# A change to a kernel

A Trainium2 kernel in Tile. Each change is traced through the code before it is run; then its result is given, and at the end why.

## The inputs

From the reference program:

~~~python
D_MODEL = 1024
BATCH = 1
SEQ = 1024
DEPTH = 1
DEC_BATCH = 8
DEC_SEQ = 16
PAST_LEN = 1024
CHUNK = 64
N_PAST_CHUNKS = 8
BAND = (N_PAST_CHUNKS + 1) * CHUNK
HEAD_DIM = 64
ATT_W = D_MODEL // 2
N_HEADS = ATT_W // HEAD_DIM
CONV_CH = D_MODEL - ATT_W
N_CONV_GROUPS = CONV_CH // HEAD_DIM
MIX_W = ATT_W + CONV_CH
PROJ_W = 3 * ATT_W + 3 * CONV_CH
CONV_W = 3
REL_CLIP = 128
D_FF = ((8 * D_MODEL // 3 + 127) // 128) * 128
EPS = 1e-6
NEG_INF = -1e30
SCALE = HEAD_DIM ** -0.5
kernel_name = "hybrid_streaming_encoder_step"
_first_inputs = setup_inputs
_narrow_inputs = setup_inputs
~~~

The reference program's inputs, by name, type and shape:

~~~text
x_prompt: float32 [1, 1024, 1024]
x_sample: float32 [8, 16, 1024]
cache_attn_k: float32 [1, 8, 512, 8, 64]
cache_attn_v: float32 [1, 8, 512, 8, 64]
state_mix_conv: float32 [1, 8, 2, 512]
state_ffn_conv: float32 [1, 8, 2, 5632]
ln1: float32 [1, 1024]
w_in: float32 [1, 1024, 3072]
rel_table: float32 [1, 8, 257]
conv_w: float32 [1, 3, 512]
attn_g: float32 [1, 512]
conv_g: float32 [1, 512]
w_out: float32 [1, 1024, 1024]
ln2: float32 [1, 1024]
w_up: float32 [1, 1024, 5632]
fconv_w: float32 [1, 3, 5632]
fconv_b: float32 [1, 5632]
w_down: float32 [1, 2816, 1024]
final_norm: float32 [1024]
~~~

## The kernel

This version passes the check below. Parts that the changes do not touch are left out, as marked.

~~~python
from collections import deque
from contextlib import ExitStack
import numpy as np
import concourse.bass as bass
import concourse.tile as tile
from concourse import mybir
from concourse._compat import with_exitstack
F32 = mybir.dt.float32
R32 = mybir.dt.float32r
AF = mybir.ActivationFunctionType
ALU = mybir.AluOpType
P = 128
D = 1024
KT = 8
NB = 3
BT = 384
TOK = 1152
SEQ = 1024
NS = 8
TS = 16
NF = 22
PAIRS = 4
PAST = 512
NK = PAST + TS
EXT = 2 + SEQ + NS * (TS + 2)
CV = EXT - 2
EPS = 1e-6
NEG = -1e30
C_ID, C_ONE, C_IND, C_ST, C_SM, C_SC, C_END = 0, 128, 129, 161, 289, 293, 294
def ext_parts(t, b):
    if b < 2:
        return [((0, BT), t[:, 2 + b * BT : 2 + (b + 1) * BT])]
    smp = t[:, 2 + SEQ :].rearrange("p (s w) -> p s w", w=TS + 2)
    return [((0, 256), t[:, 2 + 768 : 2 + SEQ]), ((256, 384), smp[:, :, 2 : TS + 2])]
def conv_parts(t, b):
    if b < 2:
        return [((0, BT), t[:, b * BT : (b + 1) * BT])]
    smp = t[:, 2 + SEQ : 2 + SEQ + NS * (TS + 2)].rearrange("p (s w) -> p s w", w=TS + 2)
    return [((0, 256), t[:, 768:SEQ]), ((256, 384), smp[:, :, 0:TS])]
def like(ap, ref):
    if len(ref.shape) == 3:
        return ap.rearrange("p (s t) -> p s t", t=TS)
    return ap
@with_exitstack
def body(ctx: ExitStack, tc: tile.TileContext, A: dict):
    nc = tc.nc
    PSUM = bass.MemoryType.PSUM
    act, vec, pool, pe, sync = nc.scalar, nc.vector, nc.gpsimd, nc.tensor, nc.sync
    cp = ctx.enter_context(tc.tile_pool(name="cp", bufs=1))
    wp = ctx.enter_context(tc.tile_pool(name="wp", bufs=2))
    hp = ctx.enter_context(tc.tile_pool(name="hp", bufs=5))
    pa = ctx.enter_context(tc.tile_pool(name="pa", bufs=4, space=PSUM))
    dp = ctx.enter_context(tc.tile_pool(name="dp", bufs=1, space=bass.MemoryType.DRAM))
    x2d = [dp.tile([P, TOK], F32, name=f"x2d{c}", tag=f"x2d{c}") for c in range(KT)]
    cst = cp.tile([P, C_END], F32, name="cst")
    vecs = cp.tile([P, 36], F32, name="vecs")
    cw = cp.tile([P, 4, 3], F32, name="cw")
    chist = cp.tile([P, 4, NS, 2], F32, name="chist")
    cpst = cp.tile([P, 4, 2], F32, name="cpst")
    fw = cp.tile([P, 2 * NF, 4], F32, name="fw")
    RB = cp.tile([P, TOK], F32, name="RB")
    RT = cp.tile([P, 9], F32, name="RT")
    selr = cp.tile([P, P], R32, name="selr")
    ident = cst[:, C_ID : C_ID + P]
    selc = cst[:, C_SC : C_SC + 1]
    allone = cp.tile([P, P], F32, name="allone")
    pool.memset(allone, 1.0)
    ind = cst[:, C_IND : C_IND + 32]
    selt = [cst[:, C_ST + 64 * h : C_ST + 64 * h + 64] for h in range(2)]
    smask = cst[:, C_SM : C_SM + 4]
    ln1, ln2, fing = vecs[:, 0:8], vecs[:, 8:16], vecs[:, 16:24]
    again, cgain = vecs[:, 24:28], vecs[:, 28:32]
    def bank(name):
        return pa.tile([P, 512], F32, tag="a", name=name)
    def load_w(src, wh=None, wl=None):
        wr = wp.tile([P, 1024], F32, tag="wr", name="wr")
        sync.dma_start(wr, src)
        if wh is None:
            wh = wp.tile([P, 1024], R32, tag="wh", name="wh")
            wl = wp.tile([P, 1024], R32, tag="wl", name="wl")
        act.activation(wh, wr, AF.Copy)
        vec.tensor_tensor(wl, wr, wh.bitcast(F32), ALU.subtract)
        return wh, wl
    def mm3(ps, lh, ll, rh, rl, start, stop):
        pe.matmul(ps, lh, rh, start=start, stop=False)
        pe.matmul(ps, lh, rl, start=False, stop=False)
        pe.matmul(ps, ll, rh, start=False, stop=stop)
    def unit(w, H, L, b, ks=range(KT), ps=None):
        wh, wl = w
        ps = bank("pu")[:, :BT] if ps is None else ps
        for k in ks:
            c = slice(k * P, (k + 1) * P)
            bs = slice(b * BT, (b + 1) * BT)
            mm3(ps, wh[:, c], wl[:, c], H(k)[:, bs], L(k)[:, bs], k == 0, k == KT - 1)
        return ps
    def rsqrt(tp, ve, out, npart=P, tag="h", width=BT, bufs=4):
        r = tp.tile([P, width], F32, tag=tag, name="rsr", bufs=bufs)[:npart, : ve.shape[1]]
        t = tp.tile([P, width], F32, tag=tag, name="rst", bufs=bufs)[:npart, : ve.shape[1]]
        act.activation(r, ve, AF.Sqrt)
        vec.reciprocal(r, r)
        vec.tensor_tensor(t, r, r, ALU.mult)
        vec.scalar_tensor_tensor(t, t, -0.5, ve, ALU.mult, ALU.mult)
        vec.scalar_tensor_tensor(out, t, 1.5, r, ALU.add, ALU.mult)
    def rstd_of(tp, rows, weight, rt, bank):
        n = len(rows)
        ps = bank("rs")
        for t, row in enumerate(rows):
            pe.matmul(ps[:, t : t + 1], row, weight, start=True, stop=True)
        ve = tp.tile([P, 9], F32, tag="rv", name="ve", bufs=4)[:, :n]
        vec.tensor_scalar(ve, ps[:, :n], EPS, None, ALU.add)
        rsqrt(tp, ve, rt, tag="rv", width=9, bufs=4)
        for lo in range(0, n, 3):
            ps = bank("rb")
            for t in range(lo, lo + 3):
                d = tp.tile([P, P], F32, tag="s", name="rd", bufs=4)
                vec.tensor_scalar(d, allone, rt[:, t : t + 1], None, ALU.mult)
                pe.matmul(ps[:, (t - lo) * P : (t - lo + 1) * P], d, ident, start=True, stop=True)
            yield lo // 3, ps[:, :BT]
    def block_rstd(tp, part, sq, rt, bank):
        st = bank("st")
        for k in range(KT):
            c = slice(32 * (k % 4), 32 * (k % 4) + 32)
            pe.matmul(st[c, :BT], allone[:, :32], sq(k), start=k < 4, stop=k >= 4)
        act.activation(part, st[:, :BT], AF.Copy)
        rows = [part[:, t * P : (t + 1) * P] for t in range(3)]
        ((_, ps),) = rstd_of(tp, rows, selc, rt, bank)
        return ps
    XH = [hp.tile([P, 4, TOK], R32, tag="H", name=f"XH{i}") for i in range(2)]
    XL = [hp.tile([P, 4, TOK], R32, tag="H", name=f"XL{i}") for i in range(2)]
    def xh(k):
        return XH[k // 4][:, k % 4]
    def xl(k):
        return XL[k // 4][:, k % 4]
    AR = hp.tile([P, 4, TOK], F32, tag="H", name="AR")
    with ExitStack() as s2:
        p2a = s2.enter_context(tc.tile_pool(name="p2a", bufs=1))
        p2 = s2.enter_context(tc.tile_pool(name="p2", bufs=1))
        pst = s2.enter_context(tc.tile_pool(name="pst", bufs=1, space=PSUM))
        def big(dt=F32, name="t"):
            return p2.tile([P, EXT], dt, tag="t", name=name, bufs=3)
        def small(name, dt=F32):
            return p2.tile([P, BT], dt, tag="h", name=name, bufs=4)
        def scrap(name):
            return p2.tile([P, P], F32, tag="s", name=name, bufs=4)
        def half(name):
            return p2.tile([P, 9 * 256], F32, tag="V2", name=name, bufs=2)
        def load_x(b):
            xr = [p2a.tile([P, 2, BT], F32, tag="k4", name="xr", bufs=6) for _ in range(4)]
            for q in range(4):
                sync.dma_start(xr[q], A["x"][b, :, 2 * q : 2 * q + 2])
            return xr
        def split_x(b, xr):
            bs = slice(b * BT, (b + 1) * BT)
            for k in range(KT):
# ... lines 155 to 159 left out
            for q in range(4):
                act.activation(xr[q], xr[q], AF.Square)
        def rstd_x(b, xr):
            ps = block_rstd(p2, small("rp"), lambda k: xr[k // 2][:, k % 2], RT[:, 3 * b : 3 * b + 3], wide)
            vec.tensor_copy(RB[:, b * BT : (b + 1) * BT], ps)
        def wide(name):
            return pst.tile([P, 1024], F32, tag="T" if name == "rs" else "S", name=name)
        def group_norm(src, gain):
            st = bank("pg")
            for b in range(NB):
                sq = small("gsq")
                act.activation(sq, src[:, b * BT : (b + 1) * BT], AF.Square)
                pe.matmul(st[32 * b : 32 * b + 32, :BT], ind, sq, start=True, stop=True)
            ve = small("gve")
            vec.tensor_scalar(ve[:96], st[:96, :BT], EPS, None, ALU.add)
            y = small("gy")
            rsqrt(p2, ve[:96], y[:96], 96)
            yh, yl = small("yh", R32), small("yl", R32)
            act.activation(yh[:96], y[:96], AF.Copy)
            vec.tensor_tensor(yl[:96], y[:96], yh[:96].bitcast(F32), ALU.subtract)
            def rest():
                for b in range(NB):
                    ex = bank("pe")[:, :BT]
                    rs = slice(32 * b, 32 * b + 32)
                    pe.matmul(ex, selr[rs], yh[rs], start=True, stop=False)
                    pe.matmul(ex, selr[rs], yl[rs], start=False, stop=True)
                    v = src[:, b * BT : (b + 1) * BT]
                    vec.scalar_tensor_tensor(v, v, gain, ex, ALU.mult, ALU.mult)
            return rest
        VH = {}
        def v_tile(hf, w, tt):
            ps = bank("pv")[:, :256]
            for k in range(KT):
                wh, wl = w[k // 4]
                ks = slice((k % 4) * 256, (k % 4 + 1) * 256)
                xs = slice(tt * P, (tt + 1) * P)
                pe.matmul(ps, xh(k)[:, xs], wh[:, ks], start=k == 0, stop=False)
                pe.matmul(ps, xl(k)[:, xs], wh[:, ks], start=False, stop=False)
                pe.matmul(ps, xh(k)[:, xs], wl[:, ks], start=False, stop=k == KT - 1)
            act.activation(VH[hf][:, tt * 256 : (tt + 1) * 256], ps, AF.Copy, scale=RT[:, tt : tt + 1])
        def v_done(hf):
            v = VH[hf].rearrange("p (t c) -> p t c", t=9)
            pool.dma_start(A["vout"][:, :, hf * 256 : (hf + 1) * 256], v[:, 4:9])
            pool.tensor_copy(VS[:, hf * 256 : (hf + 1) * 256], v[:, 8])
        def v_half(hf):
            w = [load_w(A["wv"][hf, q]) for q in range(2)]
            VH[hf] = half(f"VH{hf}")
            for tt in range(9):
                v_tile(hf, w, tt)
                if tt == 8:
                    v_done(hf)
                yield
        NQ = p2.tile([P, PAIRS, P], F32, name="NQ")
        NKt = p2.tile([P, PAIRS, P], F32, name="NKt")
        VS = p2.tile([P, 512], F32, name="VS")
        QK = {}
        def q_block(w, QF, b, ps=None):
            ps = unit(w, xh, xl, b) if ps is None else ps
            bs = slice(b * BT, (b + 1) * BT)
            vec.scalar_tensor_tensor(QF[:, bs], ps, 0.125, RB[:, bs], ALU.mult, ALU.mult)
        def k_block(w, KF, b, ps=None):
            ps = unit(w, xh, xl, b) if ps is None else ps
            bs = slice(b * BT, (b + 1) * BT)
            vec.tensor_tensor(KF[:, bs], ps, RB[:, bs], ALU.mult)
        def qk_done(g, QF, KF):
            pool.dma_start(A["kout"][g], KF[:, 512:TOK])
            pool.tensor_copy(NQ[:, g], QF[:, SEQ:TOK])
            pool.tensor_copy(NKt[:, g], KF[:, SEQ:TOK])
            QK[g] = QF, KF
        def project_qk(g):
            wq = load_w(A["win"][g])
            QF = big(name="QF")
            for b in range(NB):
                q_block(wq, QF, b)
                yield
            wk = load_w(A["win"][4 + g])
            KF = big(name="KF")
            for b in range(NB):
                k_block(wk, KF, b)
                if b == NB - 1:
                    qk_done(g, QF, KF)
                yield
        def stacks(QF, KF, hd):
            own = slice(64 * hd, 64 * hd + 64)
            oth = slice(64 - 64 * hd, 128 - 64 * hd)
            QS, KH, KL = (p2a.tile([P, SEQ], R32, tag="k4", name=n, bufs=6) for n in ("QS", "KH", "KL"))
# ... lines 246 to 252 left out
        def load_bias(h):
            bt = p2a.tile([P, 640], F32, tag="P", name="bt", bufs=6)
            sync.dma_start(bt, A["tab"][h])
            pool.memset(bt[0:64, 576:640], NEG)
            pool.memset(bt[64:128, 0:64], NEG)
            return bt
        def softmax(S, bias, n, halves):
            SC = p2a.tile([P, 640], F32, tag="P", name="SC", bufs=6)
            nl = p2.tile([P, 2], F32, tag="nl", name="nl", bufs=4)
# ... lines 262 to 275 left out
        def prompt_front(i, st, bt):
            QS, KH, KL = st
            kt0 = max(0, i - 4)
            n = (i - kt0 + 1) * P
            S = pst.tile([P, 1024], F32, tag="S", name="S")
            q = QS[:, i * P : (i + 1) * P]
            parts = [(0, 0, n)] if n <= 512 else [(0, 0, 320), (512, 320, 320)]
            for dst, off, w in parts:
                ks = slice(kt0 * P + off, kt0 * P + off + w)
                pe.matmul(S[:, dst : dst + w], q, KH[:, ks], start=True, stop=False)
                pe.matmul(S[:, dst : dst + w], q, KL[:, ks], start=False, stop=True)
            SC, l = softmax(S, bt[:, 640 - n : 640], n, n > 512)
            pool.tensor_scalar(SC[:, :n], SC[:, :n], l, 0.0, ALU.mult, ALU.add)
            return SC, kt0, n // P
        def prompt_back(SC, n):
            T = pst.tile([P, 1024], F32, tag="T", name="T")
            for c in range(n):
                pe.transpose(T[:, c * P : (c + 1) * P], SC[:, c * P : (c + 1) * P], ident)
            act.activation(SC[:, : n * P], T[:, : n * P], AF.Copy)
        def prompt_pv(h, i, pt):
            O = bank("po")
# ... lines 297 to 310 left out
        def load_kc(g, j):
            KC = []
            for q in range(2):
                kc = p2a.tile([P, 2, NK], F32, tag="k4", name="KC", bufs=6)
                for s in range(2):
                    sync.dma_start(kc[:, s, :PAST], A["kc"][g, 4 * j + 2 * q + s])
                    t0 = (4 * j + 2 * q + s) * TS
                    pool.tensor_copy(kc[:, s, PAST:], NKt[:, g, t0 : t0 + TS])
                KC.append(kc)
            return KC
        def load_vc(g, j):
            VC = []
            for q in range(2):
                vc = p2a.tile([P, 2, 4, P], F32, tag="k4", name="VC", bufs=6)
                for s in range(2):
                    sync.dma_start(vc[:, s], A["vc"][g, 4 * j + 2 * q + s])
                VC.append(vc)
            return VC
        def load_sb(g):
            SB = p2a.tile([P, 640], F32, tag="P", name="SB", bufs=6)
            for s in range(4):
                for hd in range(2):
                    r0 = 32 * s + 16 * hd
                    sync.dma_start(SB[r0 : r0 + 16, :NK], A["tab"][2 * g + hd, 0:TS, :NK])
            return SB
        def sample_front(g, j, SB, KC):
# ... lines 337 to 340 left out
            for hd in range(2):
                rs = slice(64 * hd, 64 * hd + 64)
                pool.tensor_copy(
                    qb[rs, :, 16 * hd : 16 * hd + 16],
                    NQ[rs, g, j * 64 : j * 64 + 64].rearrange("p (s t) -> p s t", t=TS),
                )
            S = pst.tile([P, 1024], F32, tag="S", name="S")
# ... lines 348 to 360 left out
        def sample_t(SC, np_):
            T = pst.tile([P, 1024], F32, tag="T", name="T")
            for c in range(4):
                pe.transpose(T[:, c * P : (c + 1) * P], SC[:, c * P : (c + 1) * P], ident)
            pe.transpose(T[:, 512:640], np_.rearrange("p s t -> p (s t)"), ident)
            act.activation(SC, T[:, :640], AF.Copy)
        def sample_pv(g, j, PT, l, VC):
            O = bank("pso")
            for c in range(4):
                for s in range(4):
                    pe.matmul(
                        O[32 * s : 32 * s + 32, :P],
                        PT[:, c * P + 32 * s : c * P + 32 * s + 32],
                        VC[s // 2][:, s % 2, c],
                        start=c == 0,
                        stop=False,
                    )
            pe.matmul(O[:, :P], PT[:, 512:640], VS[:, g * P : (g + 1) * P], start=False, stop=True)
            om = scrap("om")
            vec.tensor_scalar(om, O[:, :P], l, None, ALU.mult)
            return om
        def sample_out(g, j, om):
            O2 = bank("pso2")
            for hd in range(2):
                rs = slice(64 * hd, 64 * hd + 64)
                pe.matmul(O2[rs, :64], om[:, rs], selt[hd], start=True, stop=True)
            act.activation(AR[:, g, SEQ + 64 * j : SEQ + 64 * j + 64], O2[:, :64], AF.Copy)
        ZH = {}
        def mixer(j):
            wc = load_w(A["win"][12 + j])
            cf = big(name="cf")
            for b in range(NB):
                ps = unit(wc, xh, xl, b)
                bs = slice(b * BT, (b + 1) * BT)
                vec.tensor_tensor(cf[:, bs], ps, RB[:, bs], ALU.mult)
                yield
            wu = load_w(A["win"][16 + j])
            ext = big(name="ext")
            pool.memset(ext[:, 0:2], 0.0)
            smp = ext[:, 2 + SEQ :].rearrange("p (s w) -> p s w", w=TS + 2)
            pool.tensor_copy(smp[:, :, 0:2], chist[:, j])
            for b in range(NB):
                ps = unit(wu, xh, xl, b)
                bs = slice(b * BT, (b + 1) * BT)
                hu = small("hu")
                vec.tensor_tensor(hu, ps, RB[:, bs], ALU.mult)
                for (lo, hi), dst in ext_parts(ext, b):
                    vec.tensor_tensor(dst, like(hu[:, lo:hi], dst), like(cf[:, b * BT + lo : b * BT + hi], dst), ALU.mult)
                yield
            pool.tensor_copy(cpst[:, j], ext[:, SEQ : SEQ + 2])
            pool.tensor_copy(chist[:, j], smp[:, :, TS : TS + 2])
            cv = big(name="cv")
            act.activation(cv[:, :CV], ext[:, 0:CV], AF.Copy, scale=cw[:, j, 0:1])
            for i in (1, 2):
                vec.scalar_tensor_tensor(cv[:, :CV], ext[:, i : i + CV], cw[:, j, i : i + 1], cv[:, :CV], ALU.mult, ALU.add)
            wb = load_w(A["win"][8 + j])
            if j % 2 == 0:
                ZH[j // 2] = half(f"ZH{j // 2}")
            z = ZH[j // 2][:, (j % 2) * TOK : (j % 2 + 1) * TOK]
            for b in range(NB):
                ps = unit(wb, xh, xl, b)
                bs = slice(b * BT, (b + 1) * BT)
                zb = small("zb")
                vec.tensor_tensor(zb, ps, RB[:, bs], ALU.mult)
                for (lo, hi), c in conv_parts(cv, b):
                    vec.tensor_tensor(like(z[:, b * BT + lo : b * BT + hi], c), like(zb[:, lo:hi], c), c, ALU.mult)
                yield
            defer(1, lambda: defer(3, group_norm(z, cgain[:, j : j + 1])))
        fillers, later = deque(), []
        def defer(n, f):
            later.append([n, f])
        def fill(n):
            while n > 0 and fillers:
                try:
                    next(fillers[0])
                except StopIteration:
                    fillers.popleft()
                    continue
                n -= 1
                for e in later:
                    e[0] -= 1
                for e in [e for e in later if e[0] <= 0]:
                    later.remove(e)
                    e[1]()
        def drain():
            while fillers:
                fill(1)
# ... lines 448 to 450 left out
        xr = load_x(0)
        wk = load_w(A["win"][4])
        split_x(0, xr)
        QF, KF = big(name="QF"), big(name="KF")
        for b in range(NB):
# ... lines 456 to 462 left out
            k_block(wk, KF, b, pk)
            xr = nxt
        qk_done(0, QF, KF)
        sel = scrap("sel")
        pool.dma_start(sel, A["sel"])
        vec.tensor_copy(selr, sel)
        pool.dma_start(cw, A["cw"])
        pool.dma_start(chist, A["chist"])
        pool.dma_start(fw, A["fw"])
        plan = [(v_half(0), 9, 4), (project_qk(1), 6, 14), (v_half(1), 9, 22), (project_qk(2), 6, 30), (project_qk(3), 6, 46)]
        fillers.extend(f for f, _, _ in plan)
        due, at, t0 = [0.0], 0, 0
        for _, n, t in plan:
            due += [at + n * (x + 1) / (t - t0) for x in range(t - t0)]
            at, t0 = at + n, t
        while len(due) <= 54:
            due.append(float(at))
        while len(due) <= 64:
            due.append(due[-1] + 1.0)
        done = 0
        fill(3)
        done = 3
        st, bt = {}, {}
        for h in range(2):
            st[h] = stacks(*QK[0], h)
            bt[h] = load_bias(h)
        flow = [(h, i) for h in range(8) for i in range(8)]
        pair, prev = [], None
        def finish(prev):
            h, i, p = prev
            prompt_back(p[0], p[2])
            pair.append(p)
        for t, (h, i) in enumerate(flow):
            if i == 6 and 1 <= h < 7:
                st[h + 1] = stacks(*QK[(h + 1) // 2], (h + 1) % 2)
                bt[h + 1] = load_bias(h + 1)
            cur = (h, i, prompt_front(i, st[h], bt[h]))
            if prev is not None:
                finish(prev)
            if t == 54:
                fillers.extend([mixer(0), mixer(1), mixer(2), mixer(3)])
            n = max(0, int(due[t + 1]) - done)
            fill(n)
            done += n
            if len(pair) == 2:
                prompt_pv(prev[0], prev[1] - 1, pair)
                pair.clear()
            prev = cur
        finish(prev)
        fill(1)
        prompt_pv(7, 6, pair)
        order = [(g, j) for g in range(PAIRS) for j in range(2)]
        SB = {0: load_sb(0)}
        KC, VC = {order[0]: load_kc(*order[0])}, {order[0]: load_vc(*order[0])}
        for n, (g, j) in enumerate(order):
            if j == 0 and g + 1 < PAIRS:
                SB[g + 1] = load_sb(g + 1)
            if n + 1 < len(order):
                KC[order[n + 1]] = load_kc(*order[n + 1])
            SC, l, np_ = sample_front(g, j, SB[g], KC[g, j])
            fill(1)
            sample_t(SC, np_)
            fill(1 if n % 2 else 0)
            om = sample_pv(g, j, SC, l, VC[g, j])
            if n + 1 < len(order):
                VC[order[n + 1]] = load_vc(*order[n + 1])
            fill(1 if n == 7 else 0)
            sample_out(g, j, om)
            if j == 1:
                defer(1, lambda g=g: defer(2, group_norm(AR[:, g], again[:, g : g + 1])))
        drain()
        MH, ML = ([hp.tile([P, 4, TOK], R32, tag="H", name=n) for _ in range(2)] for n in ("MH", "ML"))
        def run_later():
            now, later[:] = [f for _, f in later], []
            for f in now:
                f()
        def mh(k):
            return MH[k // 4][:, k % 4]
        def ml(k):
            return ML[k // 4][:, k % 4]
        def split_m(k, parts=1):
            src = AR[:, k] if k < 4 else ZH[(k - 4) // 2][:, (k % 2) * TOK : (k % 2 + 1) * TOK]
            for p in range(parts):
                ps = slice(p * TOK // parts, (p + 1) * TOK // parts)
                act.activation(mh(k)[:, ps], src[:, ps], AF.Copy)
                vec.tensor_tensor(ml(k)[:, ps], src[:, ps], mh(k)[:, ps].bitcast(F32), ALU.subtract)
        split_m(0, 3)
        wo = [load_w(A["wout"][c]) for c in range(2)]
        run_later()
        early = {}
        for k in range(1, 7):
            split_m(k)
        for c, b in ((0, 0), (0, 1), (0, 2)):
            early[c, b] = unit(wo[c], mh, ml, b, range(7))
        run_later()
        assert not later
        split_m(7, 3)
        for (c, b), ps in early.items():
            unit(wo[c], mh, ml, b, [7], ps)
        pool.dma_start(A["cpout"], cpst)
        pool.dma_start(A["csout"], chist)
    ctx2 = ctx.enter_context(ExitStack())
    hq = ctx2.enter_context(tc.tile_pool(name="hq", bufs=3, reuse_waits="tile"))
    p3 = ctx2.enter_context(tc.tile_pool(name="p3", bufs=1, reuse_waits="tile"))
    pb = ctx2.enter_context(tc.tile_pool(name="pb", bufs=4, space=PSUM, reuse_waits="tile"))
    flip = [0]
    def bank(name):
        flip[0] ^= 1
        return (pa if flip[0] else pb).tile([P, 512], F32, tag="a", name=name)
    def big3(name, dt=F32):
        return p3.tile([P, EXT], dt, tag="t", name=name, bufs=4)
    H2 = [q.tile([P, 4, TOK], R32, tag="H", name=f"H2{n}") for n, q in enumerate((hq, hq, hq, hp))]
    H2H, H2L = H2[0::2], H2[1::2]
    def h2h(k):
        return H2H[k // 4][:, k % 4]
    def h2l(k):
        return H2L[k // 4][:, k % 4]
    sqa = big3("sqa")
    for c in range(KT):
        w = wo[c] if c < 2 else load_w(A["wout"][c])
        x2 = big3("x2")
        sync.dma_start(x2[:, :TOK].rearrange("p (b t) -> p b t", b=NB), A["x"][:, :, c].rearrange("b p t -> p b t"))
        for b in range(NB):
            ps = early[c, b] if (c, b) in early else unit(w, mh, ml, b)
            bs = slice(b * BT, (b + 1) * BT)
            vec.tensor_tensor(x2[:, bs], ps, x2[:, bs], ALU.add)
        pool.dma_start(x2d[c], x2[:, :TOK])
        for bs in [slice(0, TOK)] if c < KT - 1 else [slice(b * BT, (b + 1) * BT) for b in range(NB)]:
            act.activation(h2h(c)[:, bs], x2[:, bs], AF.Copy, scale=ln2[:, c : c + 1])
# ... lines 592 to 600 left out
    ACC = [hp.tile([P, 4, TOK], F32, tag="H", name=f"ACC{i}") for i in range(2)]
    for c in range(KT):
        sync.dma_start(ACC[c // 4][:, c % 4], x2d[c])
    fhist = p3.tile([P, 2 * NF, NS, 2], F32, tag="fhist", name="fhist")
    fpst = p3.tile([P, 2 * NF, 2], F32, tag="fpst", name="fpst")
    sync.dma_start(fhist, A["fhist"])
    U0, U1 = (hp.tile([P, 4 * TOK], R32, tag="H", name=f"U{i}") for i in range(2))
    AHL = [(u[:, o : o + TOK], u[:, o + TOK : o + 2 * TOK]) for u, o in ((U0, 0), (U0, 2 * TOK), (U1, 0))]
    W1 = p3.tile([P, 2048], R32, name="W1")
    WD = [(u[:, o : o + 1024], u[:, o + 1024 : o + 2048]) for u, o in ((U1, 2 * TOK), (W1, 0))]
    def spread_rstd2():
        rows = [sqa[:, t * P : (t + 1) * P] for t in range(9)]
        for b, ps in rstd_of(p3, rows, cst[:, C_ONE : C_ONE + 1], RT, bank):
            vec.tensor_copy(RB[:, b * BT : (b + 1) * BT], ps)
    def up_tile(n, between=None):
        w = load_w(A["wup"][n])
        ext = big3("fe")
        pool.memset(ext[:, 0:2], 0.0)
        smp = ext[:, 2 + SEQ :].rearrange("p (s w) -> p s w", w=TS + 2)
        pool.tensor_copy(smp[:, :, 0:2], fhist[:, n])
        pss = []
        if between is not None:
            pss = [unit(w, h2h, h2l, b) for b in range(NB)]
            between()
        for b in range(NB):
            ps = pss[b] if pss else unit(w, h2h, h2l, b)
            for (lo, hi), dst in ext_parts(ext, b):
                vec.tensor_tensor(dst, like(ps[:, lo:hi], dst), like(RB[:, b * BT + lo : b * BT + hi], dst), ALU.mult)
        pool.tensor_copy(fpst[:, n], ext[:, SEQ : SEQ + 2])
        pool.tensor_copy(fhist[:, n], smp[:, :, TS : TS + 2])
        cv = big3("fc")
        act.activation(cv[:, :CV], ext[:, 0:CV], AF.Identity, scale=fw[:, n, 0:1], bias=fw[:, n, 3:4])
        for i in (1, 2):
            vec.scalar_tensor_tensor(cv[:, :CV], ext[:, i : i + CV], fw[:, n, i : i + 1], cv[:, :CV], ALU.mult, ALU.add)
        return cv
    def act_tile(f, dst):
        ga = up_tile(f, spread_rstd2 if f == 0 else None)
        act.activation(ga[:, :CV], ga[:, :CV], AF.Silu)
        va = up_tile(NF + f)
        m = va
        vec.tensor_tensor(m[:, :SEQ], ga[:, :SEQ], va[:, :SEQ], ALU.mult)
        gs, vs = (
            t[:, 2 + SEQ : 2 + SEQ + NS * (TS + 2)].rearrange("p (s w) -> p s w", w=TS + 2)[:, :, 0:TS] for t in (ga, va)
        )
        ms = p3.tile([P, P], F32, tag="s", name="ms", bufs=4)
        vec.tensor_tensor(ms.rearrange("p (s t) -> p s t", t=TS), gs, vs, ALU.mult)
        hi, lo = dst if dst is not None else (big3("ah", R32), big3("al", R32))
        for src, o, n in ((m, 0, SEQ), (ms, SEQ, P)):
            act.activation(hi[:, o : o + n], src[:, :n], AF.Copy)
            vec.tensor_tensor(lo[:, o : o + n], src[:, :n], hi[:, o : o + n].bitcast(F32), ALU.subtract)
        return hi, lo
    def down(acts, wd, units):
        for c, b in units:
            ps = bank("pd")[:, :BT]
            bs = slice(b * BT, (b + 1) * BT)
            for n, ((hi, lo), w) in enumerate(zip(acts, wd)):
                cs = slice(c * P, (c + 1) * P)
                mm3(ps, w[0][:, cs], w[1][:, cs], hi[:, bs], lo[:, bs], n == 0, n == len(acts) - 1)
            av = ACC[c // 4][:, c % 4, bs]
            vec.tensor_tensor(av, ps, av, ALU.add)
    every = [(c, b) for c in range(KT) for b in range(NB)]
    prev = None
# ... lines 663 to 670 left out
        prev = [a0, a1], [load_w(A["wdn"][f + n], *(() if last else WD[n])) for n in range(2)]
    def final(b):
        bs = slice(b * BT, (b + 1) * BT)
        sq = hq.tile([P, KT, BT], F32, tag="H", name="sq3")
        for c in range(KT):
            act.activation(sq[:, c], ACC[c // 4][:, c % 4, bs], AF.Square)
        ps = block_rstd(p3, big3("rp")[:, :BT], lambda k: sq[:, k], RT[:, 3 * b : 3 * b + 3], bank)
        for c in range(KT):
            av = ACC[c // 4][:, c % 4, bs]
            vec.scalar_tensor_tensor(av, av, fing[:, c : c + 1], ps, ALU.mult, ALU.mult)
            if c % 2:
                sync.dma_start(A["y"][b, :, c - 1 : c + 1], ACC[c // 4][:, c % 4 - 1 : c % 4 + 1, bs])
    for b in range(NB):
        units = [(c, b) for c in range(KT)]
        down(*prev, units[:3])
        if b:
            final(b - 1)
        down(*prev, units[3:])
    final(NB - 1)
    sync.dma_start(A["fpout"], fpst)
    sync.dma_start(A["fsout"], fhist)
def kernel(**inputs):
    import concourse.bacc as bacc
# ... lines 694 to 698 left out
    def col_tiles(w):
        return w.reshape(KT, P, -1, P).transpose(2, 1, 0, 3).reshape(-1, P, KT * P)
    cst = np.zeros((P, C_END), f32)
    r = np.arange(P)
    cst[:, C_ID : C_ID + P] = np.eye(P)
    cst[:, C_ONE] = 1.0 / D
    cst[::32, C_SC] = 1.0 / D
    cst[:64, C_IND : C_IND + 16] = 1.0 / 64
    cst[64:, C_IND + 16 : C_IND + 32] = 1.0 / 64
    sel = np.zeros((P, P), f32)
    sel[::32, :64] = 1.0
    sel[16::32, 64:] = 1.0
    for h in range(2):
        own = (r[:, None] // 16 % 2) == h
        cst[:, C_ST + 64 * h : C_ST + 64 * h + 64] = own & ((r[:, None] // 32 * 16 + r[:, None] % 16) == np.arange(64))
    cst[:, C_SM : C_SM + 4] = (r[:, None] // 32) == np.arange(4)[None, :]
    def feat(v):
        return v.reshape(-1, P).T
# ... lines 717 to 727 left out
        "win": col_tiles(i["w_in"][0][:, cols]),
# ... lines 729 to 743 left out
    outs = {
        "y": (NB, P, KT, BT),
        "kout": (PAIRS, P, 640),
        "vout": (P, 5, 512),
        "cpout": (P, 4, 2),
        "csout": (P, 4, NS, 2),
# ... lines 750 to 754 left out
    A = {}
    for k, v in ins.items():
        A[k] = nc.dram_tensor("in_" + k, v.shape, mybir.dt.from_np(v.dtype), kind="ExternalInput").ap()
    for k, s in outs.items():
        A[k] = nc.dram_tensor("out_" + k, s, F32, kind="ExternalOutput").ap()
# ... lines 760 to 782 left out
~~~

## The check

Each version is built for the chip and then run in the instruction-level simulator with its race detector on. The run must end, and the outputs must be finite and agree with the reference within bounds. A version can fail by a data race, a semaphore race, a deadlock, NaN or inf, wrong values, a read of memory that it has not written, or a refusal by the build. The simulator fills memory that was never written with NaN and refuses most reads of bytes that still belong to an earlier tile. Tile gives a tile its slot at its first write; tiles of one tag take their slots in the order in which the code first writes them, while other ready work may be reordered; a deadlock over slots is found when the kernel is built.

## Change 1, to the kernel above

~~~diff
--- before.py
+++ after.py
@@ -13,6 +13,7 @@
 D = 1024
 KT = 8
 NB = 3
+GT = 288
 BT = 384
 TOK = 1152
 SEQ = 1024
@@ -26,7 +27,10 @@
 CV = EXT - 2
 EPS = 1e-6
 NEG = -1e30
-C_ID, C_ONE, C_IND, C_ST, C_SM, C_SC, C_END = 0, 128, 129, 161, 289, 293, 294
+C_ID, C_ONE, C_IND, C_SM, C_SC, C_END = 0, 128, 129, 193, 197, 198
+SFILL = (2, 1, 2, 1, 2, 1, 2, 1)
+def PLAN(v, qk, mx):
+    return [(v, 0, 9, 4), (qk, 1, 6, 14), (v, 1, 9, 22), (qk, 2, 6, 30), (mx, 0, 9, 40), (qk, 3, 6, 46), (mx, 1, 9, 62)]
 def ext_parts(t, b):
     if b < 2:
         return [((0, BT), t[:, 2 + b * BT : 2 + (b + 1) * BT])]
@@ -57,16 +61,14 @@
     cw = cp.tile([P, 4, 3], F32, name="cw")
     chist = cp.tile([P, 4, NS, 2], F32, name="chist")
     cpst = cp.tile([P, 4, 2], F32, name="cpst")
-    fw = cp.tile([P, 2 * NF, 4], F32, name="fw")
     RB = cp.tile([P, TOK], F32, name="RB")
     RT = cp.tile([P, 9], F32, name="RT")
-    selr = cp.tile([P, P], R32, name="selr")
+    selr = cp.tile([P, 2, P], R32, name="selr")
     ident = cst[:, C_ID : C_ID + P]
     selc = cst[:, C_SC : C_SC + 1]
-    allone = cp.tile([P, P], F32, name="allone")
+    allone = cp.tile([P, 32], F32, name="allone")
     pool.memset(allone, 1.0)
-    ind = cst[:, C_IND : C_IND + 32]
-    selt = [cst[:, C_ST + 64 * h : C_ST + 64 * h + 64] for h in range(2)]
+    ind = [cst[:, C_IND + 32 * n : C_IND + 32 * n + 32] for n in range(2)]
     smask = cst[:, C_SM : C_SM + 4]
     ln1, ln2, fing = vecs[:, 0:8], vecs[:, 8:16], vecs[:, 16:24]
     again, cgain = vecs[:, 24:28], vecs[:, 28:32]
@@ -93,14 +95,16 @@
             bs = slice(b * BT, (b + 1) * BT)
             mm3(ps, wh[:, c], wl[:, c], H(k)[:, bs], L(k)[:, bs], k == 0, k == KT - 1)
         return ps
-    def rsqrt(tp, ve, out, npart=P, tag="h", width=BT, bufs=4):
+    def rsqrt(tp, ve, out=None, npart=P, tag="h", width=BT, bufs=3):
         r = tp.tile([P, width], F32, tag=tag, name="rsr", bufs=bufs)[:npart, : ve.shape[1]]
         t = tp.tile([P, width], F32, tag=tag, name="rst", bufs=bufs)[:npart, : ve.shape[1]]
         act.activation(r, ve, AF.Sqrt)
         vec.reciprocal(r, r)
         vec.tensor_tensor(t, r, r, ALU.mult)
         vec.scalar_tensor_tensor(t, t, -0.5, ve, ALU.mult, ALU.mult)
+        out = r if out is None else out
         vec.scalar_tensor_tensor(out, t, 1.5, r, ALU.add, ALU.mult)
+        return out
     def rstd_of(tp, rows, weight, rt, bank):
         n = len(rows)
         ps = bank("rs")
@@ -112,15 +116,15 @@
         for lo in range(0, n, 3):
             ps = bank("rb")
             for t in range(lo, lo + 3):
-                d = tp.tile([P, P], F32, tag="s", name="rd", bufs=4)
-                vec.tensor_scalar(d, allone, rt[:, t : t + 1], None, ALU.mult)
+                d = tp.tile([P, P], F32, tag="s", name="rd", bufs=3)
+                vec.tensor_scalar(d, ident, 0.0, rt[:, t : t + 1], ALU.mult, ALU.add)
                 pe.matmul(ps[:, (t - lo) * P : (t - lo + 1) * P], d, ident, start=True, stop=True)
             yield lo // 3, ps[:, :BT]
     def block_rstd(tp, part, sq, rt, bank):
         st = bank("st")
         for k in range(KT):
             c = slice(32 * (k % 4), 32 * (k % 4) + 32)
-            pe.matmul(st[c, :BT], allone[:, :32], sq(k), start=k < 4, stop=k >= 4)
+            pe.matmul(st[c, :BT], allone, sq(k), start=k < 4, stop=k >= 4)
         act.activation(part, st[:, :BT], AF.Copy)
         rows = [part[:, t * P : (t + 1) * P] for t in range(3)]
         ((_, ps),) = rstd_of(tp, rows, selc, rt, bank)
@@ -137,11 +141,11 @@
         p2 = s2.enter_context(tc.tile_pool(name="p2", bufs=1))
         pst = s2.enter_context(tc.tile_pool(name="pst", bufs=1, space=PSUM))
         def big(dt=F32, name="t"):
-            return p2.tile([P, EXT], dt, tag="t", name=name, bufs=3)
+            return p2.tile([P, EXT], dt, tag="t", name=name, bufs=4)
         def small(name, dt=F32):
-            return p2.tile([P, BT], dt, tag="h", name=name, bufs=4)
+            return p2.tile([P, BT], dt, tag="h", name=name, bufs=3)
         def scrap(name):
-            return p2.tile([P, P], F32, tag="s", name=name, bufs=4)
+            return p2.tile([P, P], F32, tag="s", name=name, bufs=3)
         def half(name):
             return p2.tile([P, 9 * 256], F32, tag="V2", name=name, bufs=2)
         def load_x(b):
@@ -164,28 +168,35 @@
             vec.tensor_copy(RB[:, b * BT : (b + 1) * BT], ps)
         def wide(name):
             return pst.tile([P, 1024], F32, tag="T" if name == "rs" else "S", name=name)
-        def group_norm(src, gain):
+        def group_norm(srcs, gains):
             st = bank("pg")
-            for b in range(NB):
-                sq = small("gsq")
-                act.activation(sq, src[:, b * BT : (b + 1) * BT], AF.Square)
-                pe.matmul(st[32 * b : 32 * b + 32, :BT], ind, sq, start=True, stop=True)
-            ve = small("gve")
-            vec.tensor_scalar(ve[:96], st[:96, :BT], EPS, None, ALU.add)
-            y = small("gy")
-            rsqrt(p2, ve[:96], y[:96], 96)
-            yh, yl = small("yh", R32), small("yl", R32)
-            act.activation(yh[:96], y[:96], AF.Copy)
-            vec.tensor_tensor(yl[:96], y[:96], yh[:96].bitcast(F32), ALU.subtract)
+            for n, src in enumerate(srcs):
+                for b in range(4):
+                    sq = small("gsq")[:, :GT]
+                    act.activation(sq, src[:, b * GT : (b + 1) * GT], AF.Square)
+                    pe.matmul(st[32 * b : 32 * b + 32, :GT], ind[n], sq, start=n == 0, stop=n == 1)
+            ve = small("gve")[:, :GT]
+            vec.tensor_scalar(ve, st[:, :GT], EPS, None, ALU.add)
+            y = rsqrt(p2, ve)
+            yh, yl = small("yh", R32)[:, :GT], small("yl", R32)[:, :GT]
+            act.activation(yh, y, AF.Copy)
+            vec.tensor_tensor(yl, y, yh.bitcast(F32), ALU.subtract)
             def rest():
-                for b in range(NB):
-                    ex = bank("pe")[:, :BT]
-                    rs = slice(32 * b, 32 * b + 32)
-                    pe.matmul(ex, selr[rs], yh[rs], start=True, stop=False)
-                    pe.matmul(ex, selr[rs], yl[rs], start=False, stop=True)
-                    v = src[:, b * BT : (b + 1) * BT]
-                    vec.scalar_tensor_tensor(v, v, gain, ex, ALU.mult, ALU.mult)
+                for n, (src, gain) in enumerate(zip(srcs, gains)):
+                    for b in range(4):
+                        ex = bank("pe")[:, :GT]
+                        rs = slice(32 * b, 32 * b + 32)
+                        pe.matmul(ex, selr[rs, n], yh[rs], start=True, stop=False)
+                        pe.matmul(ex, selr[rs, n], yl[rs], start=False, stop=True)
+                        v = src[:, b * GT : (b + 1) * GT]
+                        vec.scalar_tensor_tensor(v, v, gain, ex, ALU.mult, ALU.mult)
             return rest
+        def norm_pair(kind, n):
+            if kind == "a":
+                srcs, gains = [AR[:, 2 * n + m] for m in range(2)], again
+            else:
+                srcs, gains = [ZH[n][:, m * TOK : (m + 1) * TOK] for m in range(2)], cgain
+            defer(1, lambda: defer(3, group_norm(srcs, [gains[:, 2 * n + m : 2 * n + m + 1] for m in range(2)])))
         VH = {}
         def v_tile(hf, w, tt):
             ps = bank("pv")[:, :256]
@@ -209,7 +220,6 @@
                 if tt == 8:
                     v_done(hf)
                 yield
-        NQ = p2.tile([P, PAIRS, P], F32, name="NQ")
         NKt = p2.tile([P, PAIRS, P], F32, name="NKt")
         VS = p2.tile([P, 512], F32, name="VS")
         QK = {}
@@ -223,7 +233,7 @@
             vec.tensor_tensor(KF[:, bs], ps, RB[:, bs], ALU.mult)
         def qk_done(g, QF, KF):
             pool.dma_start(A["kout"][g], KF[:, 512:TOK])
-            pool.tensor_copy(NQ[:, g], QF[:, SEQ:TOK])
+            pool.tensor_copy(AR[:, g, SEQ:TOK], QF[:, SEQ:TOK])
             pool.tensor_copy(NKt[:, g], KF[:, SEQ:TOK])
             QK[g] = QF, KF
         def project_qk(g):
@@ -342,7 +352,7 @@
                 rs = slice(64 * hd, 64 * hd + 64)
                 pool.tensor_copy(
                     qb[rs, :, 16 * hd : 16 * hd + 16],
-                    NQ[rs, g, j * 64 : j * 64 + 64].rearrange("p (s t) -> p s t", t=TS),
+                    AR[rs, g, SEQ + j * 64 : SEQ + j * 64 + 64].rearrange("p (s t) -> p s t", t=TS),
                 )
             S = pst.tile([P, 1024], F32, tag="S", name="S")
             for hf in range(2):
@@ -381,31 +391,31 @@
             return om
         def sample_out(g, j, om):
             O2 = bank("pso2")
+            pick = ident.rearrange("p (s h t) -> p s h t", s=4, h=2)
             for hd in range(2):
                 rs = slice(64 * hd, 64 * hd + 64)
-                pe.matmul(O2[rs, :64], om[:, rs], selt[hd], start=True, stop=True)
+                pe.matmul(O2[rs, :64].rearrange("p (s t) -> p s t", s=4), om[:, rs], pick[:, :, hd], start=True, stop=True)
             act.activation(AR[:, g, SEQ + 64 * j : SEQ + 64 * j + 64], O2[:, :64], AF.Copy)
         ZH = {}
         def mixer(j):
             wc = load_w(A["win"][12 + j])
-            cf = big(name="cf")
-            for b in range(NB):
-                ps = unit(wc, xh, xl, b)
-                bs = slice(b * BT, (b + 1) * BT)
-                vec.tensor_tensor(cf[:, bs], ps, RB[:, bs], ALU.mult)
-                yield
-            wu = load_w(A["win"][16 + j])
             ext = big(name="ext")
             pool.memset(ext[:, 0:2], 0.0)
             smp = ext[:, 2 + SEQ :].rearrange("p (s w) -> p s w", w=TS + 2)
             pool.tensor_copy(smp[:, :, 0:2], chist[:, j])
             for b in range(NB):
+                ps = unit(wc, xh, xl, b)
+                for (lo, hi), dst in ext_parts(ext, b):
+                    rb = RB[:, b * BT + lo : b * BT + hi]
+                    vec.tensor_tensor(dst, like(ps[:, lo:hi], dst), like(rb, dst), ALU.mult)
+                yield
+            wu = load_w(A["win"][16 + j])
+            for b in range(NB):
                 ps = unit(wu, xh, xl, b)
-                bs = slice(b * BT, (b + 1) * BT)
                 hu = small("hu")
-                vec.tensor_tensor(hu, ps, RB[:, bs], ALU.mult)
+                vec.tensor_tensor(hu, ps, RB[:, b * BT : (b + 1) * BT], ALU.mult)
                 for (lo, hi), dst in ext_parts(ext, b):
-                    vec.tensor_tensor(dst, like(hu[:, lo:hi], dst), like(cf[:, b * BT + lo : b * BT + hi], dst), ALU.mult)
+                    vec.tensor_tensor(dst, like(hu[:, lo:hi], dst), dst, ALU.mult)
                 yield
             pool.tensor_copy(cpst[:, j], ext[:, SEQ : SEQ + 2])
             pool.tensor_copy(chist[:, j], smp[:, :, TS : TS + 2])
@@ -425,7 +435,8 @@
                 for (lo, hi), c in conv_parts(cv, b):
                     vec.tensor_tensor(like(z[:, b * BT + lo : b * BT + hi], c), like(zb[:, lo:hi], c), c, ALU.mult)
                 yield
-            defer(1, lambda: defer(3, group_norm(z, cgain[:, j : j + 1])))
+            if j % 2:
+                norm_pair("z", j // 2)
         fillers, later = deque(), []
         def defer(n, f):
             later.append([n, f])
@@ -463,23 +474,18 @@
             k_block(wk, KF, b, pk)
             xr = nxt
         qk_done(0, QF, KF)
-        sel = scrap("sel")
+        sel = small("sel")[:, : 2 * P].rearrange("p (n c) -> p n c", n=2)
         pool.dma_start(sel, A["sel"])
         vec.tensor_copy(selr, sel)
         pool.dma_start(cw, A["cw"])
         pool.dma_start(chist, A["chist"])
-        pool.dma_start(fw, A["fw"])
-        plan = [(v_half(0), 9, 4), (project_qk(1), 6, 14), (v_half(1), 9, 22), (project_qk(2), 6, 30), (project_qk(3), 6, 46)]
+        plan = [(f(n), k, t) for f, n, k, t in PLAN(v_half, project_qk, mixer)]
         fillers.extend(f for f, _, _ in plan)
         due, at, t0 = [0.0], 0, 0
         for _, n, t in plan:
             due += [at + n * (x + 1) / (t - t0) for x in range(t - t0)]
             at, t0 = at + n, t
-        while len(due) <= 54:
-            due.append(float(at))
-        while len(due) <= 64:
-            due.append(due[-1] + 1.0)
-        done = 0
+        due += [float(at)] * 64
         fill(3)
         done = 3
         st, bt = {}, {}
@@ -499,8 +505,6 @@
             cur = (h, i, prompt_front(i, st[h], bt[h]))
             if prev is not None:
                 finish(prev)
-            if t == 54:
-                fillers.extend([mixer(0), mixer(1), mixer(2), mixer(3)])
             n = max(0, int(due[t + 1]) - done)
             fill(n)
             done += n
@@ -509,11 +513,13 @@
                 pair.clear()
             prev = cur
         finish(prev)
+        fillers.extend([mixer(2), mixer(3)])
         fill(1)
         prompt_pv(7, 6, pair)
         order = [(g, j) for g in range(PAIRS) for j in range(2)]
         SB = {0: load_sb(0)}
         KC, VC = {order[0]: load_kc(*order[0])}, {order[0]: load_vc(*order[0])}
+        outs = []
         for n, (g, j) in enumerate(order):
             if j == 0 and g + 1 < PAIRS:
                 SB[g + 1] = load_sb(g + 1)
@@ -522,14 +528,17 @@
             SC, l, np_ = sample_front(g, j, SB[g], KC[g, j])
             fill(1)
             sample_t(SC, np_)
-            fill(1 if n % 2 else 0)
-            om = sample_pv(g, j, SC, l, VC[g, j])
+            if outs:
+                sample_out(*outs.pop())
+                if n in (4, 8):
+                    norm_pair("a", n // 4 - 1)
+            fill(SFILL[n] - 1)
+            outs.append((g, j, sample_pv(g, j, SC, l, VC[g, j])))
             if n + 1 < len(order):
                 VC[order[n + 1]] = load_vc(*order[n + 1])
-            fill(1 if n == 7 else 0)
-            sample_out(g, j, om)
-            if j == 1:
-                defer(1, lambda g=g: defer(2, group_norm(AR[:, g], again[:, g : g + 1])))
+        fill(1)
+        sample_out(*outs.pop())
+        norm_pair("a", 1)
         drain()
         MH, ML = ([hp.tile([P, 4, TOK], R32, tag="H", name=n) for _ in range(2)] for n in ("MH", "ML"))
         def run_later():
@@ -548,19 +557,20 @@
                 vec.tensor_tensor(ml(k)[:, ps], src[:, ps], mh(k)[:, ps].bitcast(F32), ALU.subtract)
         split_m(0, 3)
         wo = [load_w(A["wout"][c]) for c in range(2)]
+        split_m(1)
+        ready = {(0, b): unit(wo[0], mh, ml, b, (0, 1)) for b in range(NB)}
+        split_m(2)
         run_later()
-        early = {}
-        for k in range(1, 7):
+        for k in (3, 4, 5):
             split_m(k)
-        for c, b in ((0, 0), (0, 1), (0, 2)):
-            early[c, b] = unit(wo[c], mh, ml, b, range(7))
+        for (c, b), ps in ready.items():
+            unit(wo[c], mh, ml, b, (2, 3, 4, 5), ps)
         run_later()
         assert not later
-        split_m(7, 3)
-        for (c, b), ps in early.items():
-            unit(wo[c], mh, ml, b, [7], ps)
-        pool.dma_start(A["cpout"], cpst)
-        pool.dma_start(A["csout"], chist)
+        for k in (6, 7):
+            split_m(k, 3)
+        for (c, b), ps in ready.items():
+            unit(wo[c], mh, ml, b, (6, 7), ps)
     ctx2 = ctx.enter_context(ExitStack())
     hq = ctx2.enter_context(tc.tile_pool(name="hq", bufs=3, reuse_waits="tile"))
     p3 = ctx2.enter_context(tc.tile_pool(name="p3", bufs=1, reuse_waits="tile"))
@@ -583,7 +593,7 @@
         x2 = big3("x2")
         sync.dma_start(x2[:, :TOK].rearrange("p (b t) -> p b t", b=NB), A["x"][:, :, c].rearrange("b p t -> p b t"))
         for b in range(NB):
-            ps = early[c, b] if (c, b) in early else unit(w, mh, ml, b)
+            ps = ready[c, b] if (c, b) in ready else unit(w, mh, ml, b)
             bs = slice(b * BT, (b + 1) * BT)
             vec.tensor_tensor(x2[:, bs], ps, x2[:, bs], ALU.add)
         pool.dma_start(x2d[c], x2[:, :TOK])
@@ -604,6 +614,8 @@
     fhist = p3.tile([P, 2 * NF, NS, 2], F32, tag="fhist", name="fhist")
     fpst = p3.tile([P, 2 * NF, 2], F32, tag="fpst", name="fpst")
     sync.dma_start(fhist, A["fhist"])
+    fw = p3.tile([P, 2 * NF, 4], F32, name="fw")
+    sync.dma_start(fw, A["fw"])
     U0, U1 = (hp.tile([P, 4 * TOK], R32, tag="H", name=f"U{i}") for i in range(2))
     AHL = [(u[:, o : o + TOK], u[:, o + TOK : o + 2 * TOK]) for u, o in ((U0, 0), (U0, 2 * TOK), (U1, 0))]
     W1 = p3.tile([P, 2048], R32, name="W1")
@@ -642,7 +654,7 @@
         gs, vs = (
             t[:, 2 + SEQ : 2 + SEQ + NS * (TS + 2)].rearrange("p (s w) -> p s w", w=TS + 2)[:, :, 0:TS] for t in (ga, va)
         )
-        ms = p3.tile([P, P], F32, tag="s", name="ms", bufs=4)
+        ms = p3.tile([P, P], F32, tag="s", name="ms", bufs=3)
         vec.tensor_tensor(ms.rearrange("p (s t) -> p s t", t=TS), gs, vs, ALU.mult)
         hi, lo = dst if dst is not None else (big3("ah", R32), big3("al", R32))
         for src, o, n in ((m, 0, SEQ), (ms, SEQ, P)):
@@ -703,14 +715,12 @@
     cst[:, C_ID : C_ID + P] = np.eye(P)
     cst[:, C_ONE] = 1.0 / D
     cst[::32, C_SC] = 1.0 / D
-    cst[:64, C_IND : C_IND + 16] = 1.0 / 64
-    cst[64:, C_IND + 16 : C_IND + 32] = 1.0 / 64
-    sel = np.zeros((P, P), f32)
-    sel[::32, :64] = 1.0
-    sel[16::32, 64:] = 1.0
-    for h in range(2):
-        own = (r[:, None] // 16 % 2) == h
-        cst[:, C_ST + 64 * h : C_ST + 64 * h + 64] = own & ((r[:, None] // 32 * 16 + r[:, None] % 16) == np.arange(64))
+    for n in range(4):
+        c = C_IND + 48 * (n // 2) + 8 * (n % 2)
+        cst[64 * (n % 2) : 64 * (n % 2) + 64, c : c + 8] = 1.0 / 64
+    sel = np.zeros((P, 2, P), f32)
+    for n in range(4):
+        sel[8 * n :: 32, n // 2, 64 * (n % 2) : 64 * (n % 2) + 64] = 1.0
     cst[:, C_SM : C_SM + 4] = (r[:, None] // 32) == np.arange(4)[None, :]
     def feat(v):
         return v.reshape(-1, P).T
~~~

### Trace

**Step 1. Hunks in order.**
- Constants: `GT = 288`; `C_ST` goes; `C_SM`=193, `C_END`=198; `SFILL`, `PLAN` added.
- cp tiles: `fw` leaves cp; `selr` becomes [P,2,P]; `allone` [P,32]; `ind` is two slices.
- `rsqrt`: optional `out`, tag "h" bufs 3. `rstd_of`: `d` built from `ident`.
- Pool counts: "t" 3 to 4, "h" 4 to 3, "s" 4 to 3.
- `group_norm` takes two sources in four quadrants; `norm_pair` added.
- `NQ` removed; queries parked in `AR[:, g, SEQ:TOK]`.
- `sample_out` uses `pick`, a view of `ident`; `mixer` drops `cf`.
- Plan, sample loop, tail: new defer order, `ready` for `early`, and the two DMAs of `cpout` and `csout` deleted.
- `fw` moves to p3; host `cst` and `sel` rebuilt.

**Step 2. Space.** EXT is 1170 floats, 4680 bytes, so one more "t" slot, padded to a multiple of 32, is +4704 bytes per partition. Against it: NQ −2048, "h" −1536, "s" −512, fw −704, cst −384, allone −384, while selr adds 512. The sum while p2 is open is −352 bytes. In p3, fw adds 704 while cp lost 960 in all and "s" lost 512. No growth in either phase.

**Step 3. Indicator and selector.** For n=0..3 the code writes `c = C_IND + 48 * (n // 2) + 8 * (n % 2)`: offsets 0, 8, 48, 56. `ind[0]` covers offsets 0..31, `ind[1]` covers 32..63, so within the slices the columns are 0–7, 8–15, 16–23, 24–31. Row 32b+8n of `st` therefore holds the mean of source n//2, half n%2. `sel[8 * n :: 32, n // 2, 64 * (n % 2) ...]` picks rows 8n of each 32 for the same source and half. They agree, and 193 = 129 + 64 agrees with `C_SM`.

**Step 4. PSUM accumulation in `st`.** `start=n == 0, stop=n == 1` over four quadrants of one bank. Does one group's start clear another's bits? On the Trainium skill's page on PSUM, the clear covers the bank times the quadrants written, and groups in different quadrants are independent. Trip n=0,b=0 starts quadrant 0; n=0,b=3 starts quadrant 3; n=1,b=0 adds into quadrant 0. All 128 rows are written, so reading whole `st` is covered. The row operand at partition 96 in `selr[rs, n]` (b=3) is new; the TensorE page lists 0/32/64/96 as start partitions. Each `ex` has its own bank.

**Step 5. "h" with three slots.** `ve`, `r`, `t` fill three; `y` is `r`. `yh` takes a slot once `ve` is last read, `yl` once `t` is; both stay until `rest`. One slot remains for `hu` and `zb`. Can two `group_norm`s overlap? Count the fills after the prompt loop. PLAN sums to 54 steps, so `mixer(1)` has made its last yield by t=61. The next `fill(1)` resumes it: `norm_pair("z",0)`, then `mixer(2)` step s1, then z0's `group_norm`; its rest is at s4. Sample n=0 takes s2,s3; n=1 s4; n=2 s5,s6; n=3 s7; n=4 s8, then `norm_pair("a",0)`, run at s9, rest s12. n=5 s10; n=6 s11,s12; n=7 s13; the trailing `fill(1)` is s14. `norm_pair("a",1)` runs at s15, rest s18. `mixer(3)` ends at s18, and resuming it queues z1, which the two `run_later` calls run. No two overlap, and `assert not later` holds.

**Step 6. "t" with four slots and due times.** First writes: QF0, KF0, QF1, KF1, QF2, KF2, ext0, cv0, QF3, KF3, ext1, cv1. Stacks for h=4 occur at t=30 and need `qk_done(2)`: due[30]=30 is met at t=29. Stacks for h=6 at t=46 need due[46]=45, met at t=45. QF2 and KF2 live until stacks h=5 at t=38 while ext0 and cv0 are live: four tiles. QF3 and KF3 live until t=54 beside ext1, and cv1 is first written only at t=58: three. Later mixers use two at a time.

**Step 7. "V2".** VH0, VH1, ZH0, ZH1 over two slots. ZH0 is first written at mixer 0's step 7, about t=37; VH0's last `prompt_pv`, for h=3, is called at t=32. ZH1 comes at s7, after `prompt_pv(7, 6, pair)`. No cycle appears.

**Step 8. AR as query store.** `sample_front(g,0)` reads columns SEQ..SEQ+63; `sample_out(g,0)` overwrites them later. It now runs after `sample_front(g,1)`, which reads SEQ+64..SEQ+127: disjoint. The prompt output's store is in omitted lines of `prompt_pv`; its tokens lie below SEQ. At n=4 the popped output is (1,1), so AR 0 and 1 are complete when `norm_pair("a", 0)` is queued.

**Step 9. `pick` and `d`.** Column (s,t) of `pick[:, :, hd]` is one at row 32s+16hd+t, the same rows the old `selt` chose. `O2[rs, :64]` viewed 4×16 matches. `d` is `ident*0 + rt`, one SBUF input with one pointer scalar, finite as long as `rt` is.

**Step 10. `mixer`.** `ext` holds projection times RB, then `hu * dst` in place elementwise. The two pad columns per sample come from `chist` before, and `ext_parts` does not touch them. The products equal the old ones.

**Step 11. Tail order.** `ready` holds three banks of `pa`; z1's `st` takes the fourth, freed by `ve`; `rest` cycles the `ex` banks through it. Splits: k=0..3 follow rests at s12 and s18, k=4,5 follow s4, k=6,7 follow the second `run_later`. `unit` starts at k=0 only and stops at k=7.

**Step 12. The deleted DMAs.** The old tail had `pool.dma_start(A["cpout"], cpst)` and `pool.dma_start(A["csout"], chist)`. Both are minus lines, and no plus line names `cpout` or `csout`. Is there another writer? `mixer` still runs `pool.tensor_copy(cpst[:, j], ...)` and `pool.tensor_copy(chist[:, j], ...)`, but these stay in SBUF. `fw`'s move added a load, not a store. The host still declares `"cpout": (P, 4, 2)` and `"csout": (P, 4, NS, 2)` and allocates every entry as an ExternalOutput. The omitted lines are not changed by the diff; a second store of the same outputs there would have been redundant in the passing version and cannot be seen. On the printed lines nothing writes these tensors, and memory never written holds NaN.

**Step 13. Weighing.** Steps 2 to 11 closed on arithmetic. Step 12 is certain on every schedule: the run should build, finish, and hand back `cpout` and `csout` full of NaN. No instruction reads those bytes, so an in-kernel unwritten read is less likely to be the report than the finiteness test on outputs. Should output memory start as zeros, it would be wrong values instead. The forecast is a failure by NaN in the two convolution-state outputs.

Verdict before the run: it produces NaN or inf (chance of passing: 4 in 100).

### Result

The version produced NaN or inf.

~~~text
output 0 (1, 1024, 1024): relative error 2.355e-06 (under 2e-2 is asked for); farthest at (0, 439, 465): -0.08834408223628998 for -0.08830831199884415
output 1 (8, 16, 1024): relative error 2.397e-06 (under 2e-2 is asked for); farthest at (2, 6, 649): -0.36524730920791626 for -0.36520713567733765
output 2 (1, 1, 512, 8, 64): relative error 4.393e-07 (under 2e-2 is asked for); farthest at (0, 0, 71, 1, 49): 2.022523880004883 for 2.022520065307617
output 3 (1, 1, 512, 8, 64): relative error 4.398e-07 (under 2e-2 is asked for); farthest at (0, 0, 474, 7, 54): -3.1584906578063965 for -3.1584863662719727
output 4 (1, 1, 2, 512): relative error nan (under 2e-2 is asked for); farthest at (0, 0, 0, 0): nan for -1.1908466815948486; 1024 of 1024 elements are not finite
output 5 (1, 1, 2, 5632): relative error 1.907e-06 (under 2e-2 is asked for); farthest at (0, 0, 0, 1480): 1.395067572593689 for 1.3950430154800415
output 6 (1, 8, 16, 8, 64): relative error 4.396e-07 (under 2e-2 is asked for); farthest at (0, 1, 8, 0, 38): 1.0270111560821533 for 1.0270079374313354
output 7 (1, 8, 16, 8, 64): relative error 4.381e-07 (under 2e-2 is asked for); farthest at (0, 5, 5, 6, 46): 3.365013360977173 for 3.365016460418701
output 8 (1, 8, 2, 512): relative error nan (under 2e-2 is asked for); farthest at (0, 0, 0, 0): nan for -0.6827265024185181; 8192 of 8192 elements are not finite
output 9 (1, 8, 2, 5632): relative error 1.944e-06 (under 2e-2 is asked for); farthest at (0, 5, 0, 1849): 0.3963547348976135 for 0.396376371383667
~~~

## Trying a fix

Step 12 found this fault. Output 4, 1024 of 1024 elements not finite, and output 8, 8192 of 8192, match `cpout` (128·4·2) and `csout` (128·4·8·2) in size; the other eight outputs agree. The repair must store `cpst` and `chist` again, after `mixer(3)`.

~~~diff
--- before.py
+++ after.py
@@ -572,4 +572,6 @@
         for (c, b), ps in ready.items():
             unit(wo[c], mh, ml, b, (6, 7), ps)
+        pool.dma_start(A["cpout"], cpst)
+        pool.dma_start(A["csout"], chist)
     ctx2 = ctx.enter_context(ExitStack())
     hq = ctx2.enter_context(tc.tile_pool(name="hq", bufs=3, reuse_waits="tile"))
~~~

Both stores return at their old place, after `drain()` has run every `mixer`, so all four `j` slices of `cpst` and `chist` are written and Tile makes each store wait for the copies. Both tiles lie in `cp`, which stays open, so no space or slot changes. The eight other outputs already agreed within bounds. What remains is a fault in the stored values that the NaN could have hidden, which is unlikely because the copies to these tiles are unchanged. Chance of passing: 97 in 100.

The patched version passed the check.

The run confirms that the two missing stores were the fault, and the patch cures it with the rest of the change kept. The forecast rests on unchanged copies, but the change rewrote how `mixer` computes the `ext` they read; the pass bears those values out. Straight after `drain()` would serve too. The patched version was not run on a chip.

## Why change 1 failed

The deciding rule comes from the check: outputs must be finite, and memory never written holds NaN. No instruction reads these output tensors, so only the comparison sees the loss. Before the change, the two stores at the end of the first phase protected them.

The outputs would be wrong on a chip too: by the code no printed instruction moves these states to HBM, so the caller would get whatever bytes lay there.

The trace in hindsight. Step 12 decided it.

Recounted and holding: −352 bytes in step 2, 54 plan steps, rests at s4, s12 and s18, due[30]=30 and due[46]=45.

The first result settles the doubt that an omitted line might store these tensors, and step 13's alternative of zero-filled output memory: every element is NaN. The eight good outputs also bear out steps 3, 4, 8, 9 and 10 in the simulator, and the pass of the patched version adds the two state outputs.

Step 8 leans on the left-out store in `prompt_pv`, and step 7 on its reads of the V tiles.

To carry over. When a change removes or moves an output store, check that every element of each declared output is still written by some line.
